# A change to a kernel

A Trainium2 kernel in Tile. Each change is traced through the code before it is run; then its result is given, and at the end why.

## The inputs

From the reference program:

~~~python
D_MODEL = 1024
BATCH = 1
SEQ = 512
DEPTH = 1
MEM_LEN = 256
HD = 64
SB_HEADS = 8
FOX_HEADS = 8
MEM_HEADS = 4
MEM_HD = 128
D_SB = SB_HEADS * HD
D_FOX = FOX_HEADS * HD
D_MEM = MEM_HEADS * MEM_HD
N_BRANCH = 3
D_FF = 4 * D_MODEL
BLOCK_Q = 128
EPS = 1e-6
NEG_INF = -1e30
SPLITS = (D_SB, D_SB, D_SB, D_FOX, D_FOX, D_FOX, FOX_HEADS, D_MEM, N_BRANCH * D_MODEL)
D_IN = sum(SPLITS)
CHUNK = 64
A_HEADS = 8
A_DK = 128
A_DV = 128
A_QK = A_HEADS * A_DK
A_VW = A_HEADS * A_DV
CONV_K = 4
A_CONV_CH = 2 * A_QK + A_VW
B_HEADS = 16
B_DH = 64
B_W = B_HEADS * B_DH
BAND_CHUNKS = 8
BAND_LEN = (BAND_CHUNKS + 1) * CHUNK
MAX_REL = 256
N_REL = (CHUNK - 1) + MAX_REL + 1
M_HEADS = 4
M_DH = D_MODEL // M_HEADS
D_FF_2 = ((8 * D_MODEL + 3 * 256 - 1) // (3 * 256)) * 256
IN_SPLITS = (A_QK, A_QK, A_VW, A_VW, A_HEADS, A_HEADS, B_W, B_W, B_W, D_MODEL, D_MODEL)
N_IN = sum(IN_SPLITS)
_drawn_inputs = setup_inputs
def setup_inputs(seed=0):
    out = dict(first_inputs(seed))
    for name, value in second_inputs(seed + 1).items():
        if name != "x":
            out[name + "_2"] = value
    return out
def setup_inputs(seed=0):
    import zlib
    import numpy as np
    out = dict(_drawn_inputs(seed))
    spreads = {}
    factors = {'g_mix_norm': 5.003,
     'g_mem_norm': 8.0,
     'g_fox_q': 8.0,
     'g_fox_k': 8.0,
     'g_mem_q': 8.0,
     'g_mem_k': 8.0,
     'g_mlp_norm': 3.028,
     'norm_mix_2': 7.69,
     'head_norm_2': 8.0,
     'rel_bias_2': 3.099,
     'norm_xattn_2': 8.0,
     'norm_mem_2': 8.0,
     'norm_ffn_2': 19.347,
     'norm_final_2': 8.059}
    for name, (base, spread) in spreads.items():
        noise = np.random.default_rng([zlib.crc32(name.encode()), seed]).standard_normal(out[name].shape)
        drawn = base * np.exp(spread * noise) if base else spread * noise
        out[name] = __import__('jax').numpy.asarray(drawn.astype(out[name].dtype))
    for name, factor in factors.items():
        out[name] = (out[name] * factor).astype(out[name].dtype)
    return out
~~~

## The kernel

This version passes the check below. Parts that the changes do not touch are left out, as marked.

~~~python
import math
from contextlib import ExitStack, contextmanager
import concourse.bass as bass
import concourse.tile as tile
from concourse import mybir
from concourse.masks import make_identity
F32 = mybir.dt.float32
F32R = mybir.dt.float32r
BF16 = mybir.dt.bfloat16
AF = mybir.ActivationFunctionType
ALU = mybir.AluOpType
AX = mybir.AxisListType
PSUM = bass.MemoryType.PSUM
P = 128
T = 512
D = 1024
EPS = 1e-6
BIG = -float(2.0 ** 100)
class Pair:
    def __init__(self, hi, lo):
        self.hi, self.lo = hi, lo
    def __getitem__(self, idx):
        return Pair(self.hi[idx], self.lo[idx])
class PB:
    def __init__(self, k, nblk, n, name, tag="un"):
        self.n, self.per = n, 2048 // n
        cnt = -(-nblk // self.per)
        self.h = [k.unit(F32R, name + "h", tag) for _ in range(cnt)]
        self.l = [k.unit(F32R, name + "l", tag) for _ in range(cnt)]
    def __getitem__(self, i):
        u, c = i // self.per, (i % self.per) * self.n
        return Pair(self.h[u][:, c:c + self.n], self.l[u][:, c:c + self.n])
    def part(self, c0, nblk, n):
        o = object.__new__(PB)
        o.n, o.per = n, nblk
        o.h, o.l = [self.h[0][:, c0:c0 + nblk * n]], [self.l[0][:, c0:c0 + nblk * n]]
        return o
    def span(self, i, j):
        u, c = i // self.per, (i % self.per) * self.n
        r = lambda t: t[:, c:c + (j - i) * self.n].rearrange("p (a b) -> p a b", b=self.n)
        return Pair(r(self.h[u]), r(self.l[u]))
class K:
    def __init__(self, tc, ctx, A, dbg=None):
        self.tc, self.nc, self.A, self.dbg = tc, tc.nc, A, dbg or {}
        self.uid = 0
        e = ctx.enter_context
        self.const = e(tc.tile_pool(name="const", bufs=1))
        self.wp = e(tc.tile_pool(name="wp", bufs=1))
        self.sm = e(tc.tile_pool(name="sm", bufs=1))
        self.pools, self.cur = {}, "f"
        self.nsp = self.gshare = 0
        self.gd = {}
        self.dp = e(tc.tile_pool(name="dp", bufs=1, space=bass.MemoryType.DRAM))
    NSM = 12
    GSHARE = 2
    ONE = {"un": 10}, {"c": 10, "q": 6, "f": 8}, {"p": 2, "c": 4, "o": 1, "f": 1}
    MIX = {"un": 3}, {"c": 10, "q": 7}, {"p": 2, "c": 2, "o": 1}
    MIX_A = {}, {"v": 6, "n": 3, "f": 12, "d": 4}, {"f": 3}
    MIX_A3 = {"sk": 3}, {"sp": 6, "r": 4, "s": 8, "f": 2}, {"s": 3}
    MIX_B = {"un": 4, "y": 2, "sc": 4}, {"f": 5, "st": 4, "pt": 2, "s": 8, "h": 4}, {"p": 2, "f": 1, "s": 4, "c": 1}
    BAND = 64.0
    CHAIN = 68.0
    AHEAD = 2000
    HEAD = 8.0
    TAIL = {"un": 10}, {"c": 12, "f": 12}, {"p": 2, "c": 3, "f": 3}
    NRAW, NW = 3, 4
    @contextmanager
    def phase(self, units=None, tmp=None, ps=None):
        nm = self.nm
        with self.tc.tile_pool(name=nm("un"), bufs=1) as up, self.tc.tile_pool(name=nm("tmp"), bufs=1) as tp, \
                self.tc.tile_pool(name=nm("psp"), bufs=1, space=PSUM) as pp:
            old = dict(self.pools)
            for kind, pool, d in (("u", up, units), ("t", tp, tmp), ("p", pp, ps)):
                for tag, n in (d or {}).items():
                    self.pools[kind + tag] = (pool, kind + tag, n)
            yield
            self.pools = old
    @contextmanager
    def lane(self, name):
        old, self.cur = self.cur, name
        yield
        self.cur = old
    def weave(self, *streams, rest=None):
        live = [[0.0, lane, g, w] for lane, g, w in streams]
        while any(s[2] is not rest for s in live):
            s = min(live, key=lambda x: x[0])
            with self.lane(s[1]):
                try:
                    s[0] += next(s[2]) / s[3]
                except StopIteration:
                    live.remove(s)
    def drain(self, g):
        for _ in g:
            pass
    def alloc(self, key, shape, dt, name):
        pool, tag, n = self.pools[key]
        return pool.tile(shape, dt, name=self.nm(name), tag=tag, bufs=n)
    def nm(self, s):
        self.uid += 1
        return f"{s}_{self.uid}"
    def unit(self, dt=F32, name="un", tag="un"):
        return self.alloc("u" + tag, [P, 2048], dt, name)
    def t2(self, dt=F32, name="t2", shape=None, lane=None):
        t = self.alloc("t" + (lane or self.cur), [P, 512], dt, name)
        return t if shape is None else self._view(t, shape)
    def small(self, n, name="sm", dt=F32):
        assert n <= 16
        return self.sm.tile([P, 16], dt, name=self.nm(name), tag="sm" + self.cur, bufs=self.NSM)[:, :n]
    def ps(self, shape=None, name="ps"):
        t = self.alloc("p" + self.cur, [P, 512], F32, name)
        return t if shape is None else self._view(t, shape)
    def pp(self, shape=None, name="pp"):
        t = self.alloc("pp", [P, 512], F32, name)
        return t if shape is None else self._view(t, shape)
    def _view(self, t, shape):
        n = 1
        for s in shape:
            n *= s
        v = t[:, :n]
        if len(shape) == 1:
            return v
        names = "abcd"[: len(shape)]
        return v.rearrange("p (" + " ".join(names) + ") -> p " + " ".join(names), **{c: s for c, s in zip(names, shape)})
    def consts(self):
        nc, cp = self.nc, self.const
        self.idf = cp.tile([P, P], F32, name="idf")
        make_identity(nc, self.idf)
        self.idb = cp.tile([P, P], BF16, name="idb")
# ... lines 129 to 131 left out
        self.mask_sb = cp.tile([P, P], BF16, name="mask_sb")
# ... lines 133 to 135 left out
        self.mask_ca = cp.tile([P, P], BF16, name="mask_ca")
# ... lines 137 to 143 left out
        self.ntri = cp.tile([P, P], F32R, name="ntri")
# ... lines 145 to 147 left out
        self.nones = cp.tile([P, P], F32R, name="nones")
        nc.vector.tensor_copy(self.nones, m4)
        self.sel = cp.tile([P, 8], F32R, name="sel")
        self.nsel = cp.tile([P, 8], F32R, name="nsel")
# ... lines 152 to 159 left out
        self.ones = cp.tile([P, 1], F32, name="ones")
        nc.gpsimd.memset(self.ones, 1.0)
        self.half = cp.tile([P, 32], F32, name="half")
        nc.gpsimd.memset(self.half, -0.5)
    def col(self, ap, n, name):
        t = self.const.tile([P, n], F32, name=name)
        self.nc.scalar.dma_start(t, ap.rearrange("(k p) -> p k", p=P))
        return t
    def hi(self, out, in_, scale=1.0, eng="a"):
        if eng == "a":
            self.nc.scalar.activation(out, in_, AF.Copy if isinstance(scale, float) else AF.Identity, scale=scale)
        elif eng == "v":
            if isinstance(scale, float) and scale == 1.0:
                self.nc.vector.tensor_copy(out, in_)
            else:
                self.nc.vector.tensor_scalar(out, in_, scale, None, op0=ALU.mult)
        else:
            self.nc.gpsimd.tensor_copy(out, in_)
    def lo(self, out, in_, hi, scale=1.0, eng="v"):
        if isinstance(scale, float) and scale == 1.0:
            (self.nc.vector if eng == "v" else self.nc.gpsimd).tensor_tensor(out, in_, hi, op=ALU.subtract)
        else:
            self.nc.vector.scalar_tensor_tensor(out, in_, scale, hi, op0=ALU.mult, op1=ALU.subtract)
    def split(self, pair, in_, scale=1.0, eh="a", el="v"):
        self.hi(pair.hi, in_, scale, eh)
        self.lo(pair.lo, in_, pair.hi, scale, el)
    def mm3(self, out, a, b, start=False, stop=False):
        mm = self.nc.tensor.matmul
        mm(out, lhsT=a.hi, rhs=b.hi, start=start, stop=False, skip_group_check=True)
        mm(out, lhsT=a.hi, rhs=b.lo, start=False, stop=False, skip_group_check=True)
        mm(out, lhsT=a.lo, rhs=b.hi, start=False, stop=stop, skip_group_check=True)
    def mm(self, out, lhsT, rhs, start=False, stop=False):
        self.nc.tensor.matmul(out, lhsT=lhsT, rhs=rhs, start=start, stop=stop, skip_group_check=True)
    def table(self, name):
        self.tc.keep_in_program_order(self.nc.scalar.preload_act_table_set(name))
    def wslab(self, w, cols, kc=8):
        nc = self.nc
        tot = sum(n for _, n in cols)
        for k0 in range(0, kc, 4):
            nk = min(4, kc - k0)
            raw = self.wp.tile([P, nk, tot], F32, name=self.nm("raw"), tag="raw", bufs=self.NRAW)
            o = 0
            for c, n in cols:
                nc.sync.dma_start(raw[:, :, o:o + n], w[k0 * P:(k0 + nk) * P, c:c + n].rearrange("(k p) c -> p k c", p=P))
                o += n
            for k in range(0, nk, 2):
                hi = self.wp.tile([P, 2, tot], F32R, name=self.nm("whi"), tag="whi", bufs=self.NW)
                lo = self.wp.tile([P, 2, tot], F32R, name=self.nm("wlo"), tag="wlo", bufs=self.NW)
                self.nsp += 1
                self.split(Pair(hi, lo), raw[:, k:k + 2, :], el="g" if self.nsp % 4 < self.gshare else "v")
                yield k0 + k, 2, Pair(hi, lo)
    def proj_fm(self, w, cols, hT, evac, kc=8, n=T, halves=False):
        tot = sum(m for _, m in cols)
        nb = (tot + P - 1) // P
        pss = [self.pp(name="pf") for _ in range(nb)]
        if halves:
            ws = list(self.wslab(w, cols, kc))
            for h in range(2):
                c = slice(h * n // 2, (h + 1) * n // 2)
                for i in range(nb):
                    for k0, nk, wc in ws:
                        for k in range(nk):
                            kk = k0 + k
                            self.mm3(pss[i][:, c], wc[:, k, i * P:i * P + P], hT[kk][:, c], start=kk == 0 and h == 0, stop=kk == kc - 1)
                    if h:
                        evac(i, pss[i])
            return
        for k0, nk, wc in self.wslab(w, cols, kc):
            for i in range(nb):
                m = min(P, tot - i * P)
                for k in range(nk):
                    kk = k0 + k
                    self.mm3(pss[i][:m, :n], wc[:, k, i * P:i * P + m], hT[kk][:, :n], start=kk == 0, stop=kk == kc - 1)
                if k0 + nk == kc:
                    evac(i, pss[i])
    def proj_nat(self, w, cols, hT, evac, kc=8, nt=4, halves=False):
        banks = [self.pp([2, 256], name="pn") for _ in range(nt // 2)]
        ws = self.wslab(w, cols, kc)
        for ts, ws in [((b, b + 1), list(ws)) for ws in (list(ws),) for b in range(0, nt, 2)] if halves else [(range(nt), ws)]:
            for k0, nk, wc in ws:
                for t in ts:
                    for k in range(nk):
                        kk = k0 + k
                        self.mm3(banks[t // 2][:, t % 2, :], hT[kk][:, t * P:(t + 1) * P], wc[:, k, :],
                                 start=(kk == 0 and t % 2 == 0), stop=kk == kc - 1)
                    if k0 + nk == kc and t % 2:
                        evac(t // 2, banks[t // 2])
    def rstd(self, out, ss, n, scale):
        nc = self.nc
        nc.vector.tensor_scalar(out, ss, scale, EPS, op0=ALU.mult, op1=ALU.add)
        nc.gpsimd.tensor_tensor(out, out, self.half[:, :n], op=ALU.pow)
    def row_rstd(self, xs):
        nc = self.nc
        jk = self.t2(F32, "jk")
        ss = self.small(2, "ss")
        nc.scalar.activation(jk, xs[0], AF.Square, accum_out=ss[:, 0:1])
        nc.scalar.activation(jk, xs[1], AF.Square, accum_out=ss[:, 1:2])
        r = self.small(1, "rs")
        nc.vector.tensor_add(r, ss[:, 0:1], ss[:, 1:2])
        self.rstd(r, r, 1, 1.0 / D)
        return r
    def norm_T(self, xs, g_row, dst, t):
        nc = self.nc
        r = self.row_rstd(xs)
        for hf in range(2):
            xn = self.t2(F32, "xn")
            nc.vector.scalar_tensor_tensor(xn, xs[hf], r, g_row[hf],
                                           op0=ALU.mult, op1=ALU.mult)
            with self.lane("c"):
                tp = self.ps([4, P], name="tp")
            for c in range(4):
                nc.tensor.transpose(tp[:, c, :], xn[:, c * P:(c + 1) * P], self.idf)
            self.split(dst.span(hf * 4, hf * 4 + 4)[:, :, t * P:(t + 1) * P], tp)
    def block1(self):
        nc, A = self.nc, self.A
        x = A["x"][0]
        w_in = A["w_in"][0]
        with self.tc.high_priority():
            xr = self.load_x(x, pieces=2)
            g_row = self.wide("g_mix_norm")
        self.consts()
        hT = self.norm_all(xr, g_row)
# ... lines 282 to 303 left out
        self.mkd, self.mvd = (self.dp.tile([2, P, 2048], F32, name=self.nm("md")) for _ in range(2))
        self.out_add(A["w_out"][0], mg, xr)
        self.dump("x1", xr)
        hT = self.norm_all(xr, "g_mlp_norm")
# ... lines 308 to 311 left out
        hT = self.norm_all(xr, "norm_mix_2")
# ... lines 313 to 316 left out
        self.mTd = self.dp.tile([2, P, 2048], F32, name="mTd")
# ... lines 318 to 320 left out
    def load_x(self, x, tag="un", pieces=1):
        xr = []
        for b in range(2):
            u = self.unit(F32, "xr", tag).rearrange("p (a d) -> p a d", a=2)
            for i in range(0, 2, 2 // pieces):
                a = slice(i, i + 2 // pieces)
                self.nc.sync.dma_start(u[:, a], x[b * 256:(b + 1) * 256, :].rearrange("(b p) d -> p b d", p=P)[:, a])
            xr.append(u)
        return xr
    def spill_x(self, xr):
        xd = self.dp.tile([T, D], F32, name=self.nm("xd"))
        for b in range(2):
            self.nc.sync.dma_start(xd[b * 256:(b + 1) * 256, :].rearrange("(b p) d -> p b d", p=P), xr[b])
        return xd
    def out_add(self, w, src, xr, kc=8, last=True):
        nc = self.nc
        for c in range(0, D, 256):
            def ev(b, ps, c=c):
                dst = xr[b][:, :, c:c + 256]
                nc.vector.tensor_add(dst, dst, ps)
            self.proj_nat(w, [(c, 256)], src, ev, kc, halves=last and c == D - 256)
    def norm_all(self, xr, g):
        g_row = self.wide(g) if isinstance(g, str) else g
        hT = PB(self, 8, T, "hT", "h")
        for t in range(4):
            xt = xr[t // 2][:, t % 2, :]
            self.norm_T([xt[:, 0:512], xt[:, 512:]], g_row, hT, t)
        return hT
    def mlp1(self, hT, xr):
        nc, A = self.nc, self.A
        up, dn = A["w_ff_up"][0], A["w_ff_down"][0]
        for g in range(4):
            U = PB(self, 8, T, "U")
            for sl in range(4):
                def ev(i, ps, sl=sl):
                    r = self.t2(name="relu")
                    nc.scalar.activation(r, ps, AF.Relu)
                    nc.vector.scalar_tensor_tensor(r, ps, 0.0, r, op0=ALU.max, op1=ALU.mult)
                    self.split(U[2 * sl + i], r)
                self.proj_fm(up, [(g * D + sl * 256, 256)], hT, ev, halves=g + sl == 0)
            self.out_add(dn[g * D:(g + 1) * D, :], U, xr, last=g == 3)
    def branch(self, *a, **kw):
        self.drain(self.branch_steps(*a, **kw))
    def branch_steps(self, w_in, gcol, w, O, kc, hT, merged, first=False, mg=None, ahead=1):
        nc = self.nc
        pend = []
        def gates(c):
            gt = []
            def ev(i, ps):
                g = self.t2(name="gate")
                nc.scalar.activation(g, ps, AF.Tanh, scale=0.5)
                gt.append(g)
            self.proj_fm(w_in, [(gcol + c, 256)], hT, ev)
            pend.append(gt)
        todo = list(range(0, D, 256))
        for _ in range(ahead):
# ... lines 377 to 383 left out
            def ev2(i, ps, c=c):
                m = merged[c // P + i]
                if first:
                    nc.vector.scalar_tensor_tensor(m, gt[i], 1.0, ps, op0=ALU.add, op1=ALU.mult)
                    return
                nc.vector.scalar_tensor_tensor(gt[i], gt[i], 1.0, ps, op0=ALU.add, op1=ALU.mult)
                nc.gpsimd.tensor_tensor(m, m, gt[i], op=ALU.add)
                if mg is not None:
                    self.split(mg[c // P + i], m, 0.5)
            self.proj_fm(w, [(c, 256)], O, ev2, kc=kc)
            yield 10.0
    def fmap(self, name, tag="un"):
        mu = [self.unit(F32, name, tag) for _ in range(2)]
        return [mu[i // 4][:, (i % 4) * T:(i % 4 + 1) * T] for i in range(8)]
    def qk_nat(self, w, c0, hT, dst, gcol, dh, nt=4):
        nc = self.nc
        ng = 256 // dh
        for sl in range(2):
# ... lines 402 to 418 left out
    def gain_col(self, ap, n, name, mult=None):
        t = self.const.tile([P, 1], F32, name=name)
        for r in range(0, P, n):
            self.nc.scalar.dma_start(t[r:r + n, :], ap.rearrange("o n -> n o"))
        if mult is not None:
            self.nc.vector.tensor_scalar(t, t, mult, None, op0=ALU.mult)
        return t
    TRI = {0: (0, 0), 1: (1, 0), 3: (1, 384), 2: (2, 0)}
    def causal_steps(self, scores, V, vcols, dest, biases=None):
# ... lines 428 to 431 left out
        st = [self.small(12, "st") for _ in range(2)]
# ... lines 433 to 460 left out
        for a in range(2):
            O = self.ps_o()
            for bank in ((0,), (1, 3), (2,)):
# ... lines 464 to 469 left out
                PT = Pair(self.t2(F32R, "pth")[:, :wid], self.t2(F32R, "ptl")[:, :wid])
# ... lines 471 to 475 left out
    def ps_o(self):
        return self.alloc("po", [P, 512], F32, "o")
    def score_pair(self, zs, q, k, i, first):
        n = (i + 1) * P
        for x, y in (("hi", "hi"), ("hi", "lo"), ("lo", "hi")):
            for a, z in enumerate(zs):
                r = slice(64 * a, 64 * a + 64)
                self.mm(z, getattr(q, x)[r, i * P:n], getattr(k, y)[r, :n], start=first)
            first = False
    def forgetting(self, hT):
        nc, A = self.nc, self.A
        w_in = A["w_in"][0]
        V = self.heads_v(w_in, 2560, hT)
# ... lines 489 to 493 left out
        for p in range(4):
            def scores(i, zs, first, p=p):
                n = (i + 1) * P
                self.score_pair(zs, q[p], k[p], i, first)
                for a, z in enumerate(zs):
                    h, f = 2 * p + a, slice(64 * a, 64 * a + 40)
                    self.mm(z, self.Fst[f, i * P:n], self.sel[f, h:h + 1].to_broadcast([40, n]))
                    self.mm(z, self.nsel[f, h:h + 1].to_broadcast([40, P]), self.Fst[f, :n])
                    self.mm(z[:, i * P:], self.idb, self.mask_ca)
# ... lines 503 to 505 left out
    def mem_head(self, qs, ks, scale, V, vcols, dests):
        nc = self.nc
        st = self.small(12, "st")
# ... lines 509 to 526 left out
        PT = []
# ... lines 528 to 534 left out
        for c0, dest in zip(vcols, dests):
            O = self.ps(name="o")
# ... lines 537 to 539 left out
    def _flat(self, x):
        return x.rearrange("p a b -> p (a b)")
    def mem_norm(self, mem, g):
        g_row = self.wide(g)
        mT = PB(self, 8, 256, "mT")
        for t in range(2):
            xs = [self.t2(name="ms") for _ in range(2)]
            for hf in range(2):
                self.nc.sync.dma_start(xs[hf], mem[t * P:(t + 1) * P, hf * 512:(hf + 1) * 512])
            self.norm_T(xs, g_row, mT, t)
        return mT
    def memory(self, hT):
        A = self.A
        w_in, wkv = A["w_in"][0], A["w_mem_kv"][0]
        gq = self.gain_col(A["g_mem_q"], 128, "gmq")
        gk = self.gain_col(A["g_mem_k"], 128, "gmk")
# ... lines 556 to 559 left out
        for sl in range(2):
            def ev(b, ps, sl=sl):
                self.split(mv.span(0, 2)[:, :, sl * 256:(sl + 1) * 256], ps)
            self.proj_nat(wkv, [(512 + sl * 256, 256)], mT, ev, nt=2)
        q = PB(self, 4, T, "mq")
        self.qk_nat(w_in, 3080, hT, q, gq, 128)
        with self.lane("c"):
            for h in range(4):
                self.mem_head([q[h]], [mk[h]], 128 ** -0.5, mv, [h * P], [q[h]])
        return q
    def mix2(self, hT):
        A = self.A
        w_in = A["w_in_2"][0]
        self.od = self.dp.tile([4, P, 8, P], F32, name="od")
        self.obd = self.dp.tile([2, 8, P, T], F32, name="obd")
        self.spill()
        self.gshare = self.GSHARE
        with self.phase(*self.MIX):
            band = self.band(hT)
            with self.phase(*self.MIX_A):
                for half in range(2):
                    self.weave(("f", self.prep(half, hT), 86.0), ("c", band, self.BAND), rest=band)
            with self.phase(*self.MIX_A3):
                self.weave(("s", self.solve(), 95.0), ("c", band, 230.0 - 2 * self.BAND), ("f", self.fill_z(hT), 80.0))
        self.gshare = 0
        with self.phase(*self.MIX_B):
            O_b = self.load_ob()
            self.dump("ob", O_b)
            y = self.fmap("y", "y")
            ga = self.gates(w_in, 7184, hT)
            O_a = []
            self.weave(("s", self.chain_a(O_a), self.CHAIN), ("f", self.fill_b(ga, O_b, y), 80.0))
            O_a, = O_a
            if "uo" in self.dbg:
                self.nc.gpsimd.dma_start(self.dbg["uo"], self.od)
            self.dump("oa", O_a)
            yg = PB(self, 8, T, "yg")
            self.drain(self.gated(A["w_a_out_2"][0], O_a, 7184, y, mg=yg))
            xr = self.load_x(self.xd, "y")
            mT = PB(self, 8, 256, "mT", "sc")
            for l in range(2):
                self.nc.sync.dma_start((mT.h, mT.l)[l][0].bitcast(F32), self.mTd[l])
            self.out_add(A["w_o_2"][0], yg, xr)
            self.dump("x3", xr)
            self.xd = self.spill_x(xr)
            hT = self.norm_all(xr, "norm_xattn_2")
            self.mem_values(mT, (512, 768))
            return hT
    def fill_z(self, hT):
        yield from self.silu_z(hT)
        yield from self.gates(self.A["w_in_2"][0], 8208, hT)
    def fill_b(self, ga, O_b, y):
        yield from ga
        yield from self.gated(self.A["w_b_out_2"][0], O_b, 8208, y, first=True)
    def chain_a(self, out):
        yield from self.scan()
        O = PB(self, 8, T, "oa", "sc")
        out.append(O)
        with self.lane("h"):
            self.head_norm(1)
        yield self.HEAD
        yield from self.finish_a(O)
    def gates(self, w_in, gcol, hT):
        gd = self.gd[gcol] = self.dp.tile([8, P, T], F32, name=self.nm("gd"))
        for sl in range(4):
            def ev(i, ps, sl=sl):
                g = self.t2(name="gate")
                self.nc.scalar.activation(g, ps, AF.Tanh, scale=0.5)
                self.nc.sync.dma_start(gd[2 * sl + i], g)
            self.proj_fm(w_in, [(gcol + sl * 256, 256)], hT, ev)
            yield 10.0
    def gated(self, w, O, gcol, merged, first=False, mg=None):
        nc = self.nc
        for sl in range(4):
            gt = [self.t2(name="gate") for _ in range(2)]
            for i in range(2):
                nc.sync.dma_start(gt[i], self.gd[gcol][2 * sl + i])
            def ev(i, ps, sl=sl, gt=gt):
                m = merged[2 * sl + i]
                if first:
                    nc.vector.scalar_tensor_tensor(m, gt[i], 1.0, ps, op0=ALU.add, op1=ALU.mult)
                    return
                nc.vector.scalar_tensor_tensor(gt[i], gt[i], 1.0, ps, op0=ALU.add, op1=ALU.mult)
                nc.gpsimd.tensor_tensor(m, m, gt[i], op=ALU.add)
                self.split(mg[2 * sl + i], m, 0.5)
            self.proj_fm(w, [(sl * 256, 256)], O, ev)
            yield 10.0
    def tail2(self, hT, out):
        A = self.A
        xr = self.load_x(self.xd)
        O = self.xattn(hT)
        self.out_add(A["w_mo_2"][0], O, xr)
        self.dump("x4", xr)
        hT = self.norm_all(xr, "norm_ffn_2")
        self.mlp2(hT, xr)
        self.final(xr, out)
    def load_ob(self):
        O_b = PB(self, 8, T, "ob")
        for l, us in ((0, O_b.h), (1, O_b.l)):
            for i, u in enumerate(us):
                self.nc.sync.dma_start(u.bitcast(F32).rearrange("p (a b) -> p a b", b=T), self.obd[l, 4 * i:4 * i + 4].rearrange("a p b -> p a b"))
        return O_b
    def masks2(self):
        nc, cp = self.nc, self.const
# ... lines 664 to 668 left out
        self.mL, self.mP = cp.tile([P, 64], F32, name="mL"), cp.tile([P, 64], F32, name="mP")
# ... lines 670 to 673 left out
        self.mD = cp.tile([P, 4, 32], F32, name="mD")
        nc.gpsimd.memset(self.mD, 0.0)
        self.mO = cp.tile([P, 4, 32], F32, name="mO")
# ... lines 677 to 684 left out
        tp = self.ps(name="cwt")
        nc.tensor.transpose(tp[:, :P], cw[:, :P], self.idf)
        self.cw = cp.tile([P, 96], F32, name="cwc")
        nc.vector.tensor_copy(self.cw, tp[:, :96])
    def rel_table(self):
# ... lines 690 to 697 left out
        rd = self.dp.tile([16, 640], F32, name="revd")
        nc.sync.dma_start(rd, rev)
        self.rev = self.dp.tile([16, P, 640], F32, name="revs")
        for h in range(0, 16, 4):
            nc.scalar.dma_start(self.rev[h:h + 4], rd[h:h + 4].unsqueeze(1).to_broadcast([4, P, 640]))
    def gates2_load(self):
        nc, A = self.nc, self.A
        w_in = A["w_in_2"][0]
# ... lines 706 to 709 left out
        W = Pair(*(self.t2(F32R, "wabs")[:, :320].rearrange("p (k c) -> p k c", c=40) for _ in range(2)))
        self.split(W, wf)
        self.al = al = self.const.tile([8, 2], F32, name="al")
# ... lines 713 to 715 left out
    def gates2(self, hT, W):
# ... lines 717 to 723 left out
        be = pk[32:40]
        nc.scalar.activation(be, ps[32:40, :], AF.Tanh, scale=0.5)
        nc.vector.tensor_scalar(be, be, 0.5, 0.5, op0=ALU.mult, op1=ALU.add)
# ... lines 727 to 737 left out
        G = pk[0:8]
# ... lines 739 to 754 left out
        self.E = cp.tile([P, 8, 8], F32, name="E")
# ... lines 756 to 759 left out
        self.tok = cp.tile([P, 4, 96], F32, name="tok")
# ... lines 761 to 767 left out
    def conv_silu2(self, ps, blk, out=None):
        nc = self.nc
        w = lambda tap: self.cw[:, tap * 24 + blk:tap * 24 + blk + 1]
        x, y = self.t2(name="cx", lane="v"), self.t2(name="cy", lane="v")
        nc.scalar.activation(x, ps, AF.Copy)
        nc.scalar.activation(y, x, AF.Identity, scale=w(3))
        for d in (1, 2, 3):
            nc.vector.scalar_tensor_tensor(y[:, d:], x[:, :T - d], w(3 - d), y[:, d:], op0=ALU.mult, op1=ALU.add)
        nc.scalar.activation(x, y, AF.Tanh, scale=0.5)
        out = x if out is None else out
        nc.vector.scalar_tensor_tensor(out, x, 1.0, y, op0=ALU.add, op1=ALU.mult)
        return out
# ... lines 780 to 797 left out
    def tr4(self, src, name="t4"):
        tp = self.ps([4, P], name=name)
        for t in range(4):
            self.nc.tensor.transpose(tp[:, t, :], src[:, t * P:(t + 1) * P], self.idf)
        return tp
    def bc(self, x, n=P):
        return x.unsqueeze(2).to_broadcast([P, 4, n])
    def spill(self):
        dt = lambda shape, name: self.dp.tile(shape, F32, name=self.nm(name))
        self.L, self.l32 = dt([4, 8, 4, 32, 32], "dnl"), dt([P, 8, P], "dnl32")
        self.Td = [dt([4, 8, 4, 32, 32], "dnt") for _ in range(2)]
        self.rhs = [dt([P, 2, T], "dnr") for _ in range(8)]
        self.wq, self.ku, self.pt = dt([P, 2, 4, 8, 2, 64], "dnwq"), dt([P, 4, 2, 2, 4, P], "dnku"), dt([P, 4, 2, 4, 64], "dnpt")
        self.rq = self.const.tile([P, 4, 8], F32, name="rq")
    def rows_u(self, i):
        return slice(64 - 64 * i, 128 - 64 * i)
    def prep(self, half, hT):
        nc, A = self.nc, self.A
        w_in = A["w_in_2"][0]
        b4 = lambda t: t.rearrange("p (a b) -> p a b", b=P)
        ur = self.rows_u(half)
        for hp in range(2):
            for hh in (2 * hp, 2 * hp + 1):
# ... lines 821 to 823 left out
                def ev(i, ps, h=h, hh=hh, kq=kq, eg=eg):
# ... lines 825 to 839 left out
                    r, jk = self.small(4, "l2"), self.sm.tile([P, P], F32, name=self.nm("jk"), tag="jk", bufs=2)
# ... lines 841 to 858 left out
            def ev(i, ps, hp=hp):
                h = half * 4 + 2 * hp + i
                s = self.conv_silu2(ps, 16 + h)
                tp = self.tr4(s)
                n = self.t2(name="vb")
                nc.vector.tensor_tensor(b4(n), tp, self.bc(self.hb[:, :, h]), op=ALU.mult)
                nc.sync.dma_start(self.rhs[h][:, 0, :], n)
# ... lines 866 to 884 left out
    def solve(self):
# ... lines 886 to 889 left out
        X = wk[:, 1024:2048].rearrange("p (m i) -> p m i", i=32)
# ... lines 891 to 902 left out
        nc.vector.tensor_copy(wk[:, 0:1024].rearrange("p (i m) -> p i m", m=32), X.rearrange("p m i -> p i m"))
        tf = self.unit(F32, "tf", "sk").rearrange("p (k x) -> p k x", k=2)
        for k in range(2):
            nc.sync.dma_start(self.Td[k].rearrange("b h t c j -> (b h t) (c j)"), wk[:, 1024 - k * 1024:2048 - k * 1024])
            for b in range(4):
                nc.sync.dma_start(tf[32 * b:32 * b + 32, k].rearrange("p (a c) -> p a c", c=32),
                                  self.Td[k][b].rearrange("h t r c -> r (h t) c"))
        v4 = lambda x: x.rearrange("p (t b c) -> p t b c", b=4, c=32)
        def spread(src, m, name, eng):
            out = self.t2(name=name, lane="sp")
            eng.tensor_tensor(v4(out), src.rearrange("p (t c) -> p t c", c=32).unsqueeze(2).to_broadcast([P, 4, 4, 32]),
                              m.unsqueeze(1).to_broadcast([P, 4, 4, 32]), op=ALU.mult)
            return out
        sl = [slice(t * P, t * P + P) for t in range(4)]
        def product(a, b, name):
            ps = self.ps(name=name)
            for t in range(4):
                self.mm(ps[:, sl[t]], a[:, sl[t]], b[:, sl[t]], start=t == 0)
            return ps, self.t2(name=name)
        for h in range(8):
            half, hh = h // 4, h % 4
            vb, kb = self.t2(name="vb", lane="r"), self.t2(name="kb", lane="r")
            for l, x in ((0, vb), (1, kb)):
                nc.sync.dma_start(x, self.rhs[h][:, l, :])
# ... lines 927 to 938 left out
            for e in range(2):
                nc.sync.dma_start(self.ku[self.rows_u(half), :, e, 1, hh, :], u[64 * e:64 * e + 64].rearrange("p (t c) -> p t c", t=4))
            ps, w = product(kb, TT, "w")
            nc.vector.tensor_scalar(w, ps, -1.0, None, op0=ALU.mult)
            nc.sync.dma_start(self.wq[:, half, hh, :, 1 - half, :], w.rearrange("p (n c) -> p n c", c=64))
            yield 2.0
    def scan(self):
        nc = self.nc
        S = [None, None]
        for t in range(4):
            wq, ku = self.unit(F32, "wq", "sc"), self.unit(F32, "ku", "sc")
            pt = self.t2(name="pt", shape=[2, 4, 64], lane="pt")
            nc.sync.dma_start(wq.rearrange("p (i x) -> p i x", x=256), self.wq[:, :, :, 2 * t:2 * t + 2].rearrange("p i h e a c -> p (i h) (e a c)"))
            wq = wq.rearrange("p (i h e c) -> p i h e c", i=2, h=4, e=2)
            nc.sync.dma_start(ku, self.ku[:, t].rearrange("p e k h c -> p (e k h c)"))
            nc.sync.dma_start(pt.rearrange("p e h c -> p (e h c)"), self.pt[:, t].rearrange("p e h c -> p (e h c)"))
            ku = ku.rearrange("p (e k h c) -> p e k h c", e=2, k=2, h=4)
            for e in range(2):
                for i in range(2):
                    with self.tc.high_priority(self.AHEAD):
                        S[i] = self.scan_step(i, t, e, wq[:, i, :, e], ku[:, e], pt[:, e], S[i])
                yield 6.0
            if t == 2:
                with self.lane("h"):
                    self.head_norm(0)
    def scan_step(self, i, t, e, wq, ku, pt, S):
        nc = self.nc
        n = 2 * t + e
        ur, orr = self.rows_u(i), self.rows_u(1 - i)
        wqs = self.ps([4, P], name="wqs")
        U = ku[ur, 1]
        if n:
            for hh in range(4):
                self.mm(wqs[:, hh, :], wq[:, hh], S[:, hh, :], start=hh == 0)
            U2 = self.t2(name="U", shape=[4, P])[ur]
            nc.vector.tensor_tensor(U2, wqs[ur], U, op=ALU.add)
            U = U2
        if n < 7:
            ks = self.ps([4, P], name="ks")
            for hh in range(4):
                self.mm(ks[:, hh, :], ku[ur, 0, hh, :], U[:, hh, :], start=hh == 0)
            S2 = self.t2(name="S", shape=[4, P], lane="st")
            if n == 0:
                nc.vector.tensor_copy(S2, ks)
            else:
                nc.gpsimd.tensor_tensor(S2, S, self.E[:, i * 4:i * 4 + 4, n].unsqueeze(2).to_broadcast([P, 4, P]), op=ALU.mult)
                nc.vector.tensor_tensor(S2, S2, ks, op=ALU.add)
            S = S2
        for hh in range(4):
            self.mm(wqs[orr, hh, :], pt[ur, hh, :], U[:, hh, :], start=n == 0 and hh == 0)
        o = self.t2(name="o", shape=[4, P])[orr]
        nc.scalar.activation(o, wqs[orr], AF.Copy)
        nc.sync.dma_start(self.od[t, 64 * e:64 * e + 64, i * 4:i * 4 + 4, :], o)
        return S
    def silu_z(self, hT):
        self.zd = self.dp.tile([8, P, T], F32, name="zd")
        for sl in range(4):
            def ev(b, ps, sl=sl):
                z = self.t2(name="zt")
                self.nc.scalar.activation(z, ps.rearrange("p a b -> p (a b)"), AF.Silu)
                self.nc.sync.dma_start(self.zd[2 * sl + b], z)
            self.proj_nat(self.A["w_in_2"][0], [(3 * D + sl * 256, 256)], hT, ev)
            yield 10.0
    def head_norm(self, b):
        nc = self.nc
        if b == 0:
            self.zt = self.fmap("zt")
        v = lambda x: x.rearrange("p (t h c) -> p t h c", t=2, h=2)
        a3 = lambda x: x.rearrange("p (a c) -> p a c", c=P)
        for sl in range(4):
            z = self.zt[4 * b + sl]
            nc.sync.dma_start(z, self.zd[2 * sl + b])
            sq, o = self.t2(name="osq"), self.t2(name="ol")
            nc.sync.dma_start(v(o), self.od[2 * b:2 * b + 2, :, 2 * sl:2 * sl + 2, :].rearrange("t p h c -> p t h c"))
            ss = self.small(4, "oss")
            nc.scalar.activation(sq, o, AF.Square)
            nc.vector.tensor_reduce(ss, a3(sq), axis=AX.X, op=ALU.add)
            rq, s4 = self.rq[:, 2 * b:2 * b + 2, 2 * sl:2 * sl + 2], ss.rearrange("p (t h) -> p t h", t=2)
            nc.vector.tensor_tensor(s4, s4, rq, op=ALU.mult)
            nc.vector.tensor_tensor(s4, s4, rq, op=ALU.mult)
            self.rstd(ss, ss, 4, 0.25 / P / P)
            nc.vector.scalar_tensor_tensor(s4, s4, 0.5 * P ** -0.5, rq, op0=ALU.mult, op1=ALU.mult)
            nc.vector.tensor_tensor(a3(o), a3(o), self.bc(ss), op=ALU.mult)
            nc.vector.tensor_tensor(z, o, z, op=ALU.mult)
    def finish_a(self, O):
        hn = self.gain_col(self.A["head_norm_2"], 128, "hn")
        for b in range(2):
            for sl in range(4):
                o = self.zt[4 * b + sl].rearrange("p (t h c) -> p t h c", t=2, h=2)
                tr = self.ps([2, 2, P], name="tr")
                for h in range(2):
                    for t in range(2):
                        self.nc.tensor.transpose(tr[:, h, t, :], o[:, t, h, :], self.idf)
                self.split(O.span(2 * sl, 2 * sl + 2)[:, :, 2 * b * P:(2 * b + 2) * P], tr.rearrange("p h t c -> p h (t c)"), hn)
            yield 2.0
    def band(self, hT):
        for g in range(4):
            yield from self.band4(g, hT)
    def band4(self, g, hT):
        nc = self.nc
        w_in = self.A["w_in_2"][0]
        u = self.unit(F32R, "bv")
        V = [Pair(u[:, j * 256:(j + 1) * 256], u[:, 1024 + j * 256:1280 + j * 256]) for j in range(4)]
        def ev(b, ps):
            w = lambda x: x.rearrange("p (a b) -> p a b", b=256)
            self.split(Pair(w(u[:, b * 512:(b + 1) * 512]), w(u[:, 1024 + b * 512:1536 + b * 512])), ps)
        self.proj_nat(w_in, [(6160 + g * 256, 256)], hT, ev)
        yield 10.0
        for p in (2 * g, 2 * g + 1):
            u = self.unit(F32R, "bqk")
            q, k = (Pair(u[:, c:c + 512], u[:, c + 512:c + 1024]) for c in (0, 1024))
            def ev(i, ps, q=q, k=k):
                self.split((q, k)[i], ps, -0.125 if i == 0 else 1.0)
            self.proj_fm(w_in, [(4112 + p * P, P), (5136 + p * P, P)], hT, ev)
            yield 10.0
            G = []
# ... lines 1055 to 1060 left out
            O = Pair(self.t2(F32R, "obh"), self.t2(F32R, "obl"))
# ... lines 1062 to 1065 left out
    def mem_keys(self, mT, cs):
        for c in cs:
            t = []
            def ev(i, ps, t=t):
                if not t:
                    t.append(Pair(self.t2(F32R, "mkh"), self.t2(F32R, "mkl")))
                self.split(t[0][:, i * 256:(i + 1) * 256], ps[:, :256])
            self.proj_fm(self.A["w_mkv_2"][0], [(c, 256)], mT, ev, n=256)
            for l, x in ((0, t[0].hi), (1, t[0].lo)):
                self.nc.sync.dma_start(self.mkd[l, :, 2 * c:2 * c + 512], x.bitcast(F32))
    def mem_values(self, mT, cs):
        for c in cs:
            def ev(b, ps, c=c):
                t = Pair(self.t2(F32R, "mvh", [2, 256]), self.t2(F32R, "mvl", [2, 256]))
                self.split(t, ps)
                for l, x in ((0, t.hi), (1, t.lo)):
                    self.nc.sync.dma_start(self.mvd[l].rearrange("p (b c) -> p b c", b=2)[:, :, c:c + 256], x.bitcast(F32))
            self.proj_nat(self.A["w_mkv_2"][0], [(D + c, 256)], mT, ev, nt=2)
    def xattn(self, hT):
        nc, A = self.nc, self.A
# ... lines 1086 to 1090 left out
        def head(h):
            with self.lane("cf"[h % 2]):
                self.mem_head([q[2 * h], q[2 * h + 1]], [mk[2 * h], mk[2 * h + 1]], 1.0, mv,
                              [256 * h, 256 * h + P], [q[2 * h], q[2 * h + 1]])
        for h in range(4):
            def ev(i, ps, h=h):
                self.split(q[2 * h + i], ps, 0.0625)
# ... lines 1098 to 1102 left out
    def mlp2(self, hT, xr):
        nc, A = self.nc, self.A
        wgu, wd = A["w_gate_up_2"][0], A["w_down_2"][0]
        for g0, ng in ((0, 8), (8, 8), (16, 6)):
            U = PB(self, ng, T, "U2")
            for c in range(ng):
                st = {}
                def ev(i, ps, c=c, st=st):
                    if i == 0:
                        st[0] = s = self.t2(name="silu")
                        nc.scalar.activation(s, ps, AF.Silu)
                    else:
                        s = st[0]
                        nc.vector.tensor_tensor(s, s, ps, op=ALU.mult)
                        self.split(U[c], s)
                self.proj_fm(wgu, [((g0 + c) * P, P), (2816 + (g0 + c) * P, P)], hT, ev, halves=g0 + c == 0)
            self.out_add(wd[g0 * P:(g0 + ng) * P, :], U, xr, kc=ng, last=g0 == 16)
    def final(self, xr, out):
        nc = self.nc
        g_row = self.wide("norm_final_2")
        for t in range(4):
            xt = xr[t // 2][:, t % 2, :]
            r = self.row_rstd([xt[:, 0:512], xt[:, 512:]])
            for hf in range(2):
                y = self.t2(name="y")
                nc.vector.scalar_tensor_tensor(y, xt[:, hf * 512:(hf + 1) * 512], r, g_row[hf], op0=ALU.mult, op1=ALU.mult)
                nc.sync.dma_start(out[0, t * P:(t + 1) * P, hf * 512:(hf + 1) * 512], y)
    def wide(self, name):
        ap = self.A[name]
        ts = [self.t2(name="gr") for _ in range(2)]
        for hf in range(2):
            self.nc.scalar.dma_start(ts[hf], bass.AP(tensor=ap.tensor, offset=ap.offset + hf * 512, ap=[[0, P], [1, 512]]))
        return ts
    def forget(self, hT):
        nc, A = self.nc, self.A
        w_in = A["w_in"][0]
# ... lines 1139 to 1141 left out
        W = Pair(wh, wl)
        self.split(W, wf)
        bf = self.const.tile([8, 1], F32, name="bf")
# ... lines 1145 to 1155 left out
        F = self.t2(name="F")[:8]
        nc.vector.tensor_tensor_scan(F, a, z, 0.0, op0=ALU.mult, op1=ALU.add)
        self.Fst = self.const.tile([P, T], F32R, name="Fst")
# ... lines 1159 to 1165 left out
    def heads_v(self, w, c0, hT):
        V = PB(self, 4, 512, "V")
        for sl in range(2):
            def ev(b, ps, sl=sl):
                self.split(V.span(2 * b, 2 * b + 2)[:, :, sl * 256:(sl + 1) * 256], ps)
            self.proj_nat(w, [(c0 + sl * 256, 256)], hT, ev)
        return V
    def stick_breaking(self, hT):
        nc, A = self.nc, self.A
        w_in = A["w_in"][0]
        V = self.heads_v(w_in, 1024, hT)
        q, k = PB(self, 4, T, "q"), PB(self, 4, T, "k")
        for p in range(4):
            def ev(i, ps, p=p):
                self.split((q, k)[i][p], ps, 0.125 if i == 0 else 1.0)
# ... lines 1181 to 1185 left out
    def sb_head(self, h, q, k, V):
# ... lines 1187 to 1189 left out
        R = [self.ps(name="z0"), self.ps(name="z1"), self.ps(name="z2")]
# ... lines 1191 to 1210 left out
        O = self.ps(name="sbo")
# ... lines 1212 to 1246 left out
def kern(tc, A, out, dbg=None):
    with ExitStack() as ctx:
        k = K(tc, ctx, A, dbg)
        with k.phase({"h": 4}):
            with k.phase(*k.ONE):
                hT = k.block1()
            hT = k.mix2(hT)
            with k.phase(*k.TAIL):
                k.tail2(hT, out)
_OUT = ((1, T, D), "float32")
def kernel(**inputs):
# ... lines 1258 to 1261 left out
    arrays, A = {}, {}
    for name, value in inputs.items():
        a = _np.ascontiguousarray(value)
        arrays[f"in_{name}_dram"] = a
        A[name] = nc.dram_tensor(f"in_{name}_dram", a.shape, mybir.dt.from_np(a.dtype), kind="ExternalInput").ap()
    out = nc.dram_tensor("out_0_dram", _OUT[0], mybir.dt.from_np(_np.dtype(_OUT[1])), kind="ExternalOutput").ap()
# ... lines 1268 to 1272 left out
~~~

## The check

Each version is built for the chip and then run in the instruction-level simulator with its race detector on. The run must end, and the outputs must be finite and agree with the reference within bounds. A version can fail by a data race, a semaphore race, a deadlock, NaN or inf, wrong values, a read of memory that it has not written, or a refusal by the build. The simulator fills memory that was never written with NaN and refuses most reads of bytes that still belong to an earlier tile. Tile gives a tile its slot at its first write; tiles of one tag take their slots in the order in which the code first writes them, while other ready work may be reordered; a deadlock over slots is found when the kernel is built.

## Change 1, to the kernel above

~~~diff
--- before.py
+++ after.py
@@ -60,7 +60,7 @@
     MIX_B = {"un": 4, "y": 2, "sc": 4}, {"f": 5, "st": 4, "pt": 2, "s": 8, "h": 4}, {"p": 2, "f": 1, "s": 4, "c": 1}
     BAND = 64.0
     CHAIN = 68.0
-    AHEAD = 2000
+    GA0 = 2
     HEAD = 8.0
     TAIL = {"un": 10}, {"c": 12, "f": 12}, {"p": 2, "c": 3, "f": 3}
     NRAW, NW = 3, 4
@@ -89,6 +89,13 @@
                     s[0] += next(s[2]) / s[3]
                 except StopIteration:
                     live.remove(s)
+    def slabs(self, g):
+        c = 0.0
+        for x in g:
+            c += x
+            if c >= 10.0:
+                yield c
+                c = 0.0
     def drain(self, g):
         for _ in g:
             pass
@@ -208,7 +215,9 @@
                 self.nsp += 1
                 self.split(Pair(hi, lo), raw[:, k:k + 2, :], el="g" if self.nsp % 4 < self.gshare else "v")
                 yield k0 + k, 2, Pair(hi, lo)
-    def proj_fm(self, w, cols, hT, evac, kc=8, n=T, halves=False):
+    def proj_fm(self, *a, **kw):
+        self.drain(self.proj_fm_steps(*a, **kw))
+    def proj_fm_steps(self, w, cols, hT, evac, kc=8, n=T, halves=False):
         tot = sum(m for _, m in cols)
         nb = (tot + P - 1) // P
         pss = [self.pp(name="pf") for _ in range(nb)]
@@ -232,6 +241,7 @@
                     self.mm3(pss[i][:m, :n], wc[:, k, i * P:i * P + m], hT[kk][:, :n], start=kk == 0, stop=kk == kc - 1)
                 if k0 + nk == kc:
                     evac(i, pss[i])
+            yield 1.25 * nk
     def proj_nat(self, w, cols, hT, evac, kc=8, nt=4, halves=False):
         banks = [self.pp([2, 256], name="pn") for _ in range(nt // 2)]
         ws = self.wslab(w, cols, kc)
@@ -607,12 +617,18 @@
             return hT
     def fill_z(self, hT):
         yield from self.silu_z(hT)
-        yield from self.gates(self.A["w_in_2"][0], 8208, hT)
+        yield from self.slabs(self.gates(self.A["w_in_2"][0], 8208, hT))
     def fill_b(self, ga, O_b, y):
+        for _ in range(4 * self.GA0):
+            yield next(ga)
+        yield from self.gated(self.A["w_b_out_2"][0], O_b, 8208, y, first=True)
         yield from ga
-        yield from self.gated(self.A["w_b_out_2"][0], O_b, 8208, y, first=True)
     def chain_a(self, out):
-        yield from self.scan()
+        for n, c in enumerate(self.scan()):
+            yield c
+            if n == 25:
+                with self.lane("h"):
+                    self.head_norm(0)
         O = PB(self, 8, T, "oa", "sc")
         out.append(O)
         with self.lane("h"):
@@ -626,8 +642,7 @@
                 g = self.t2(name="gate")
                 self.nc.scalar.activation(g, ps, AF.Tanh, scale=0.5)
                 self.nc.sync.dma_start(gd[2 * sl + i], g)
-            self.proj_fm(w_in, [(gcol + sl * 256, 256)], hT, ev)
-            yield 10.0
+            yield from self.proj_fm_steps(w_in, [(gcol + sl * 256, 256)], hT, ev)
     def gated(self, w, O, gcol, merged, first=False, mg=None):
         nc = self.nc
         for sl in range(4):
@@ -642,8 +657,7 @@
                 nc.vector.scalar_tensor_tensor(gt[i], gt[i], 1.0, ps, op0=ALU.add, op1=ALU.mult)
                 nc.gpsimd.tensor_tensor(m, m, gt[i], op=ALU.add)
                 self.split(mg[2 * sl + i], m, 0.5)
-            self.proj_fm(w, [(sl * 256, 256)], O, ev)
-            yield 10.0
+            yield from self.proj_fm_steps(w, [(sl * 256, 256)], O, ev)
     def tail2(self, hT, out):
         A = self.A
         xr = self.load_x(self.xd)
@@ -944,27 +958,32 @@
             yield 2.0
     def scan(self):
         nc = self.nc
-        S = [None, None]
-        for t in range(4):
-            wq, ku = self.unit(F32, "wq", "sc"), self.unit(F32, "ku", "sc")
-            pt = self.t2(name="pt", shape=[2, 4, 64], lane="pt")
-            nc.sync.dma_start(wq.rearrange("p (i x) -> p i x", x=256), self.wq[:, :, :, 2 * t:2 * t + 2].rearrange("p i h e a c -> p (i h) (e a c)"))
-            wq = wq.rearrange("p (i h e c) -> p i h e c", i=2, h=4, e=2)
-            nc.sync.dma_start(ku, self.ku[:, t].rearrange("p e k h c -> p (e k h c)"))
-            nc.sync.dma_start(pt.rearrange("p e h c -> p (e h c)"), self.pt[:, t].rearrange("p e h c -> p (e h c)"))
-            ku = ku.rearrange("p (e k h c) -> p e k h c", e=2, k=2, h=4)
-            for e in range(2):
-                for i in range(2):
-                    with self.tc.high_priority(self.AHEAD):
-                        S[i] = self.scan_step(i, t, e, wq[:, i, :, e], ku[:, e], pt[:, e], S[i])
-                yield 6.0
-            if t == 2:
-                with self.lane("h"):
-                    self.head_norm(0)
-    def scan_step(self, i, t, e, wq, ku, pt, S):
-        nc = self.nc
-        n = 2 * t + e
-        ur, orr = self.rows_u(i), self.rows_u(1 - i)
+        S, st = [None, None], [None, None]
+        for n in range(8):
+            t, e = n // 2, n % 2
+            if e == 0:
+                wq, ku = self.unit(F32, "wq", "sc"), self.unit(F32, "ku", "sc")
+                pt = self.t2(name="pt", shape=[2, 4, 64], lane="pt")
+                nc.sync.dma_start(wq.rearrange("p (i x) -> p i x", x=256), self.wq[:, :, :, 2 * t:2 * t + 2].rearrange("p i h e a c -> p (i h) (e a c)"))
+                wq = wq.rearrange("p (i h e c) -> p i h e c", i=2, h=4, e=2)
+                nc.sync.dma_start(ku, self.ku[:, t].rearrange("p e k h c -> p (e k h c)"))
+                nc.sync.dma_start(pt.rearrange("p e h c -> p (e h c)"), self.pt[:, t].rearrange("p e h c -> p (e h c)"))
+                ku = ku.rearrange("p (e k h c) -> p e k h c", e=2, k=2, h=4)
+            new = lambda i: self.scan_u(i, n, wq[:, i, :, e], ku[:, e], pt[:, e], S[i])
+            st[0] = new(0)
+            yield 1.0
+            if n:
+                S[1] = self.scan_s(1, n - 1, S[1], *st[1])
+                yield 2.0
+            S[0] = self.scan_s(0, n, S[0], *st[0])
+            yield 2.0
+            st[1] = new(1)
+            yield 1.0
+        self.scan_s(1, 7, S[1], *st[1])
+        yield 1.0
+    def scan_u(self, i, n, wq, ku, pt, S):
+        nc = self.nc
+        ur = self.rows_u(i)
         wqs = self.ps([4, P], name="wqs")
         U = ku[ur, 1]
         if n:
@@ -973,6 +992,10 @@
             U2 = self.t2(name="U", shape=[4, P])[ur]
             nc.vector.tensor_tensor(U2, wqs[ur], U, op=ALU.add)
             U = U2
+        return wqs, U, ku, pt
+    def scan_s(self, i, n, S, wqs, U, ku, pt):
+        nc = self.nc
+        ur, orr = self.rows_u(i), self.rows_u(1 - i)
         if n < 7:
             ks = self.ps([4, P], name="ks")
             for hh in range(4):
@@ -988,7 +1011,7 @@
             self.mm(wqs[orr, hh, :], pt[ur, hh, :], U[:, hh, :], start=n == 0 and hh == 0)
         o = self.t2(name="o", shape=[4, P])[orr]
         nc.scalar.activation(o, wqs[orr], AF.Copy)
-        nc.sync.dma_start(self.od[t, 64 * e:64 * e + 64, i * 4:i * 4 + 4, :], o)
+        nc.sync.dma_start(self.od[n // 2, 64 * (n % 2):64 * (n % 2) + 64, i * 4:i * 4 + 4, :], o)
         return S
     def silu_z(self, hT):
         self.zd = self.dp.tile([8, P, T], F32, name="zd")
~~~

### Trace

1. The diff, in order.
- Constants: `AHEAD` goes, `GA0 = 2` comes.
- `slabs`: a new generator that regroups costs to 10.0. It touches no tile.
- `proj_fm` becomes a drain of `proj_fm_steps`, which yields `1.25 * nk` per weight piece. It touches tags `pp`, `raw`, `whi`, `wlo`.
- `fill_z`: the gates are wrapped in `slabs`.
- `fill_b`: two gate slabs, then `gated` on `O_b`, then the other gates. It touches tags `un`, `y`, `uf` and the DRAM tile `gd`.
- `chain_a`: `head_norm(0)` now comes after scan yield 25. It touches `zt` (tag `un`), `od` and lane `h`.
- `gates` and `gated` pass the small yields on.
- `scan` and `scan_step` become `scan`, `scan_u`, `scan_s`, with chain 1 half a step behind chain 0. They touch PSUM lane `s` (4 banks), tmp lanes `s` (8), `st` (4), `pt` (2) and units `sc` (4). The priority block is gone, and `od` is indexed by `n`.

2. `proj_fm_steps`. With kc=8, `wslab` gives k0 = 0, 2, 4, 6, each nk=2, so there are four yields of 2.5. On the last, `k0 + nk == kc` calls `evac` before `yield`. The `halves` branch ends in `return`, which ends the generator after its work. The wrapper `self.drain(self.proj_fm_steps(*a, **kw))` runs everything, so plain callers get the same instruction order. `start=kk == 0` still opens each bank once, and the bank belongs to its own `pp` tile.

3. Can another stream take a `pp` bank in the middle of an accumulation? `pp` has 2 slots and a slab takes both.
- In MIX_A3, `band` also calls `proj_fm` and `proj_nat`, so interleaving there would make the first writes of band's banks wait on matmuls later in the code. `slabs` sums 2.5+2.5+2.5+2.5 = 10.0, exact in binary, and yields only after the fourth piece, which follows both evacuations. Each slab is therefore whole.
- In MIX_B the other stream is `chain_a`. Its printed calls use `self.ps` only: `wqs`, `ks` and `tr` in lane `s`. `head_norm` uses no PSUM. Nothing else takes `pp` or a weight slot, so the suspicion closes.

4. `fill_b`. `for _ in range(4 * self.GA0)` takes 8 of the 16 yields of `ga`: slabs 0 and 1 with their evacuations, and no slab is left open. `gated(..., 8208, ...)` reads `self.gd[8208]`, which `fill_z` filled in the earlier phase. The trailing `yield from ga` resumes at sl=2 and writes `gd[4..7]` of 7184. `gated(..., 7184, ...)` runs after the weave, so all eight blocks have writers. `ev` binds `sl` and `gt` as defaults, so late binding does no harm. Tag `tf` has 5 slots; one slab holds two `gt` tiles, and these are freed at evacuation.

5. Scan order by hand.
- n=0: t=0 loads; `st[0]=new(0)` yields U = `ku[ur,1]`, with no matmul. `S[1]` is skipped. `scan_s(0,0)` writes `ks`, S0 and `wqs`. Then `st[1]=new(1)`.
- n=1: `new(0)` uses S0 after step 0. `scan_s(1,0,S[1]=None)` takes the `tensor_copy` branch, so None is never read. `scan_s(0,1)` follows, then `new(1)` uses the fresh `S[1]`.
- n=4: `new(0)` uses S0 after 3; `scan_s(1,3)` uses the saved tuple with t=1's `ku` and `pt`; `scan_s(0,4)`; `new(1)`.
- n=7: `scan_s(1,6)` updates `S[1]`, `scan_s(0,7)` skips the state, and `new(1)` follows. The last line runs `scan_s(1, 7, S[1], *st[1])`.
The lambda is rebuilt each trip and called only in that trip, so `n`, `e`, `wq` and `ku` are right. `self.E[..., n]` gets the step's own n. `od[n // 2, 64 * (n % 2):...]` equals the old index.

6. Do the split steps exhaust the PSUM lane? Slots are taken at first write. At n=0, `wqs` has no write in `scan_u`, so it takes none until the `pt` matmul. At n=2 the first-write order is wqs(0,2), ks(1,1), ks(0,2), wqs(1,2), while wqs(1,1) is held from the trip before. At ks(1,1) three are held: wqs(1,1), wqs(0,2), ks(1,1). wqs(1,1) is released by its `o` copy inside `scan_s(1,1)`. At ks(0,2) at most wqs(0,2), ks(0,2) and tiles with earlier readers are held. Every release comes from code before the fourth slot is needed again, so there is no cycle.

7. Other slots. `sc`: t=2's `wq` and `ku` at n=4 reuse t=0's, whose last reader is `scan_s(1,1)` at n=2. `pt` follows the same rhythm with 2 slots. `st`: the old and new state of one chain plus one of the other make three of four. Lane `s` tmp: `U2` for each chain plus `o` tiles, well below 8. `O` takes all four `sc` units after the final `scan_s`, which comes after their last reader, `new(1)` at n=7.

8. PSUM bits. For n>0, `scan_u` opens the bank with `start=hh == 0` over all 128 partitions, and the `pt` matmuls add to `wqs[orr]`. The interposed chain writes other tiles, hence other banks. The Trainium skill's PSUM page says a first matmul clears only its own bank and written quadrants, so the partial sums survive the longer gap. The `wqs[ur]` read precedes the `pt` matmuls through U, so that pair is ordered by data.

9. `head_norm(0)` at yield 25. n=0 gives yields 0-2 and each later n gives four, so n=6 covers 23-26, and 25 follows `scan_s(0,6)`. It reads `od[0:2]`, i.e. steps 0 to 3; the last writer, `scan_s(1,3)`, ran in trip n=4. The bytes are written, and `od` is a pool tile, so its store is tracked.

10. Does `zt` deadlock with `O_b`? `un` has 4 slots and `O_b` holds 2+2, so `zt` must wait for the last `gated` matmul on a unit of `O_b`. Yield 25 is at cost 39/68 = 0.57; `gated` spans 20 to 60 of 80, i.e. 0.25 to 0.75. So the `zt` load is traced before `gated` ends. What remains of `gated` needs only `pp`, `raw`, `whi`, `wlo`, `tf` and `y`, none of them held by lane `h` or by the scan. Other ready work may pass the waiting load, so the release comes. The same forward wait existed before at 36/68 = 0.53, with `gated` running from 0.5 to 1.0; the new order frees `O_b` earlier.

11. `AHEAD` has no printed reader left after the edit. Lines of `solve`, `prep` and others are left out and are not guessed at. Dropping the priority changes scheduling only. No new operand form appears: the engine calls in `scan_u` and `scan_s` are the old ones.

12. Weighing: no step found a fault. The riskiest new access is the `zt` load waiting on `O_b`, closed by `gated` needing no slot of the chain; next are the `pp` banks in MIX_A3, closed by `if c >= 10.0`. The forecast is a pass.

Verdict before the run: it passes the check (chance of passing: 87 in 100).

### Result

The version passed the check.

## Why change 1 passed

A near version deadlocked:

~~~text
DeadlockException: Deadlock detected!
Tile pn_2513_14503 (needed by I-14511, InstMatmult from kernel.py::188) is waiting for a slot of tag 'pp' of pool 'psp_1664' (bufs=2); all of that tag's slots are held by pf_2460_14298, pf_2461_14299.
Tile whi_2529_14639 (needed by I-14641, InstActivation from kernel.py::170) is waiting for a slot of tag 'whi' of pool 'wp' (bufs=4); all of that tag's slots are held by whi_2516_14507, whi_2518_14535, whi_2521_14565, whi_2523_14593.
Tile raw_2565_14793 (needed by I-14794, InstDMACopy from kernel.py::203) is waiting for a slot of tag 'raw' of pool 'wp' (bufs=3); all of that tag's slots are held by raw_2504_14472, raw_2539_14680, raw_2560_14758.
[cut]
~~~

From that version to this one:

~~~diff
--- before.py
+++ after.py
@@ -61,5 +61,5 @@
     BAND = 64.0
     CHAIN = 68.0
-    AHEAD = 2000
+    GA0 = 2
     HEAD = 8.0
     TAIL = {"un": 10}, {"c": 12, "f": 12}, {"p": 2, "c": 3, "f": 3}
@@ -90,4 +90,11 @@
                 except StopIteration:
                     live.remove(s)
+    def slabs(self, g):
+        c = 0.0
+        for x in g:
+            c += x
+            if c >= 10.0:
+                yield c
+                c = 0.0
     def drain(self, g):
         for _ in g:
@@ -592,6 +599,5 @@
             ga = self.gates(w_in, 7184, hT)
             O_a = []
-            with self.tc.manual_schedule(engines={self.nc.tensor.engine}):
-                self.weave(("s", self.chain_a(O_a), self.CHAIN), ("f", self.fill_b(ga, O_b, y), 80.0))
+            self.weave(("s", self.chain_a(O_a), self.CHAIN), ("f", self.fill_b(ga, O_b, y), 80.0))
             O_a, = O_a
             if "uo" in self.dbg:
@@ -612,8 +618,10 @@
     def fill_z(self, hT):
         yield from self.silu_z(hT)
-        yield from self.gates(self.A["w_in_2"][0], 8208, hT)
+        yield from self.slabs(self.gates(self.A["w_in_2"][0], 8208, hT))
     def fill_b(self, ga, O_b, y):
+        for _ in range(4 * self.GA0):
+            yield next(ga)
+        yield from self.gated(self.A["w_b_out_2"][0], O_b, 8208, y, first=True)
         yield from ga
-        yield from self.gated(self.A["w_b_out_2"][0], O_b, 8208, y, first=True)
     def chain_a(self, out):
         for n, c in enumerate(self.scan()):
~~~

The easiest place to break was `fill_z` in MIX_A3, where `gates` and `band` both draw on `pp`, which has two slots. A `gates` slab takes both and now yields 2.5 four times, evacuating only before the fourth. `self.slabs(...)` passes control on only when `if c >= 10.0:` holds, so both banks have been evacuated when `band` next runs.

The near version has `yield from self.gates(...)` bare. Its message shows `pp` held by pf_2460_14298 and pf_2461_14299 while pn_2513_14503 waits. `pn` comes from `proj_nat`; `silu_z` finishes before `gates` starts, so this is likely the V projection of `band4`. The four held `whi` tiles match the four pieces of one `proj_nat` slab. whi_2529_14639, likely the last piece of the open gates slab, waits for one of them. That closes the cycle: band needs the banks, and the banks need a weight slot that band holds.

The deciding rule comes from the task's slot rule and the message: first writes of one tag follow code order, and a slot is freed only by its tile's last use. In MIX_B the small yields are safe because `chain_a` takes PSUM only through `self.ps`. The removed `manual_schedule` wraps that weave, where no `pn` is printed, so it likely plays no part; its removal alone was not run.

On a chip. No chip run of this version is shown, and a pass in the simulator leaves that open.

The trace in hindsight. The forecast was right. Step 3 decided it: it named the `pp` clash in MIX_A3 and closed it with the sum 2.5 × 4 = 10.0. It did not spell out the weight-slot half of the cycle that the near message shows.

One detail is false: step 1 lists a tag `uf` for `fill_b`. `MIX_B` has no unit tag `f`; the gate tiles come from `t2` in lane `f`, so the tag is `tf`, as steps 4 and 10 say. Recounted: yield 25 falls in n=6 (23 to 26) at cost 39, against 36 before; `gated` spans 20 to 60 of 80; from n=2 to n=6 the first writes in PSUM lane `s` come four to a trip, each finding the slot of a tile whose last read comes earlier in the code.

The pass settles, for the build and the simulator, the doubt in step 10 about `zt` waiting for `O_b`, and the left-out lines noted in step 11.

To carry over. When a generator that holds all slots of a shared tag is made to yield more finely, check for every weave it runs in whether another stream first-writes that tag, or a tag its remaining work needs, before the slots are released.
